# A change to a kernel

A Trainium2 kernel in Tile. Each change is traced through the code before it is run; then its result is given, and at the end why.

## The inputs

From the reference program:

~~~python
D_MODEL = 1024
BATCH = 1
SEQ = 512
DEPTH = 2
SB_HEADS = 4
SB_HEAD_DIM = 64
Q_BLOCK = 128
RET_HEADS = 4
RET_QK_DIM = 64
RET_V_DIM = 128
RET_CHUNK = 128
ROPE_BASE = 10000.0
POOL_GROUPS = 4
POOL_GROUP_DIM = 64
POOL_WINDOWS = (2, 4, 8, 16)
N_BRANCHES = 3
D_FF = 2816
EPS = 1e-6
SB_W = SB_HEADS * SB_HEAD_DIM
RET_QK_W = RET_HEADS * RET_QK_DIM
RET_V_W = RET_HEADS * RET_V_DIM
POOL_W = POOL_GROUPS * POOL_GROUP_DIM
SPLITS = (SB_W, SB_W, SB_W, RET_QK_W, RET_QK_W, RET_V_W, RET_V_W, POOL_W, N_BRANCHES * D_MODEL)
D_IN = SB_W * 3 + RET_QK_W * 2 + RET_V_W * 2 + POOL_W + N_BRANCHES * D_MODEL
kernel_name = "hybrid_sb_retention_pool_macaron"
_drawn_inputs = setup_inputs
def setup_inputs(seed: int = 0) -> dict:
    key = jax.random.key(seed)
    ks = jax.random.split(key, 20)
    def w(k, shape, fan_in):
        return jax.random.normal(k, shape, jnp.float32) * (fan_in ** -0.5)
    def gain(k, shape):
        return 1.0 + 0.02 * jax.random.normal(k, shape, jnp.float32)
    return {
        "x": jax.random.normal(ks[0], (BATCH, SEQ, D_MODEL), jnp.float32),
        "g_ffn1": gain(ks[1], (DEPTH, D_MODEL)),
        "w1_ffn1": w(ks[2], (DEPTH, D_MODEL, D_FF), D_MODEL),
        "w3_ffn1": w(ks[3], (DEPTH, D_MODEL, D_FF), D_MODEL),
        "w2_ffn1": w(ks[4], (DEPTH, D_FF, D_MODEL), D_FF),
        "g_mix": gain(ks[5], (DEPTH, D_MODEL)),
        "w_in": w(ks[6], (DEPTH, D_MODEL, D_IN), D_MODEL),
        "w_branch_sb": w(ks[7], (DEPTH, SB_W, D_MODEL), SB_W),
        "w_branch_ret": w(ks[8], (DEPTH, RET_V_W, D_MODEL), RET_V_W),
        "w_branch_pool": w(ks[9], (DEPTH, POOL_W, D_MODEL), POOL_W),
        "w_pool": w(ks[10], (DEPTH, POOL_GROUPS, POOL_GROUP_DIM, POOL_GROUP_DIM), POOL_GROUP_DIM),
        "pool_scale": gain(ks[11], (DEPTH, POOL_W)),
        "w_out": w(ks[12], (DEPTH, D_MODEL, D_MODEL), D_MODEL),
        "g_ffn2": gain(ks[13], (DEPTH, D_MODEL)),
        "w1_ffn2": w(ks[14], (DEPTH, D_MODEL, D_FF), D_MODEL),
        "w3_ffn2": w(ks[15], (DEPTH, D_MODEL, D_FF), D_MODEL),
        "w2_ffn2": w(ks[16], (DEPTH, D_FF, D_MODEL), D_FF),
        "g_final": gain(ks[17], (D_MODEL,)),
    }
def setup_inputs(seed=0):
    import zlib
    import numpy as np
    out = dict(_drawn_inputs(seed))
    spreads = {}
    factors = {'g_ffn1': 4.123, 'pool_scale': 20.561, 'g_ffn2': 30.424, 'g_final': 23.808, 'g_mix': 3.659}
    for name, (base, spread) in spreads.items():
        noise = np.random.default_rng([zlib.crc32(name.encode()), seed]).standard_normal(out[name].shape)
        drawn = base * np.exp(spread * noise) if base else spread * noise
        out[name] = __import__('jax').numpy.asarray(drawn.astype(out[name].dtype))
    for name, factor in factors.items():
        out[name] = (out[name] * factor).astype(out[name].dtype)
    return out
~~~

## The kernel

This version passes the check below. Parts that the changes do not touch are left out, as marked.

~~~python
from contextlib import ExitStack
import numpy as np
import concourse.bass as bass
import concourse.tile as tile
from concourse import mybir
from concourse._compat import with_exitstack
F32 = mybir.dt.float32
F32R = mybir.dt.float32r
AF = mybir.ActivationFunctionType
ALU = mybir.AluOpType
PSUM = bass.MemoryType.PSUM
P = 128
D = 1024
S = 512
L = 2
DFF = 2816
EPS = 1e-6
KD = D // P
KF = DFF // P
NB = S // P
HD = 64
NH = 4
WINDOWS = (2, 4, 8, 16)
QUADS = KF // 2
GROUPS = (range(0, 6), range(6, QUADS))
PIECE = 8
N_TABLES = 6
class Trunk:
    def __init__(self, ctx, tc, a):
        self.nc, self.tc, self.a = tc.nc, tc, a
        pool = lambda name, bufs, **k: ctx.enter_context(tc.tile_pool(name=name, bufs=bufs, **k))
        self.const = pool("const", 1)
        self.whi = pool("whi", 3)
        self.wlo = pool("wlo", 3)
        self.raw = pool("raw", 4)
        self.sums_of = pool("sums_of", 3)
        self.cc = pool("cc", 1)
        self.big = pool("big", 31)
        self.sc = pool("sc", 8)
        self.nrm = pool("nrm", 1)
        self.ps = pool("ps", 8, space=PSUM)
        self.n = 0
    def nm(self, s):
        self.n += 1
        return f"{s}_{self.n}"
    def sb(self, pool, dt=F32, w=S):
        return pool.tile([P, w], dt, tag=pool.name, name=self.nm(pool.name))
    def pair(self, dt=F32):
        return self.big.tile([P, 2, S], dt, tag="big", name=self.nm("big"))
    def acc(self, tag="ps"):
        return self.ps.tile([P, S], F32, tag=tag, bufs={"ps": 3, "po": 1}[tag], name=self.nm(tag))
    def acc2(self):
        return self.ps.tile([P, 2, S], F32, tag="mx", bufs=2, name=self.nm("mx"))
    def unit(self, src, n):
        nc = self.nc
        if self.ready:
            out, self.ready = self.ready, None
            return out
        return self.in_parts(self.load(src, n), n)
    def load(self, src, n=8 * P):
        raw = self.raw.tile([P, 8 * P], F32, tag="raw", name=self.nm("raw"))
        self.nc.sync.dma_start(raw[:, :n], src)
        return raw
    def in_parts(self, w, n=8 * P):
        hi = self.whi.tile([P, 8 * P], F32R, tag="whi", name=self.nm("whi"))
        lo = self.wlo.tile([P, 8 * P], F32R, tag="wlo", name=self.nm("wlo"))
        self.split(hi[:, :n], lo[:, :n], w[:, :n])
        return hi, lo
    def split(self, hi, lo, src):
        self.nc.scalar.copy(hi, src)
        self.nc.vector.tensor_sub(lo, src, hi.bitcast(F32))
    def parts(self, src):
        t, n = self.pair(F32R), src.shape[1]
        self.split(t[:, 0, :n], t[:, 1, :n], src)
        return t[:, 0, :n], t[:, 1, :n]
    def mm3(self, out, w, x, first, last):
        mm = self.nc.tensor.matmul
        mm(out, w[0], x[0], start=first, stop=False)
        mm(out, w[0], x[1], start=False, stop=False)
        mm(out, w[1], x[0], start=False, stop=last)
    def pin(self, instruction):
        self.tc.keep_in_program_order(instruction)
    def table_set(self, name):
        self.pin(self.nc.scalar.preload_act_table_set(name))
    def setup(self):
        nc, a, c = self.nc, self.a, self.const
        self.table_set("silu_and_others")
        self.x = c.tile([P, KD, S], F32, name="x")
        self.xp = [None] * KD
        self.gains = c.tile([P, 7, KD], F32, name="gains")
        nc.scalar.dma_start(self.gains[:], a["gains"])
        self.ready = self.start()
        self.ones = c.tile([P, P], F32, name="ones")
        nc.vector.memset(self.ones[:], 1.0)
        self.ones_r = c.tile([P, P], F32R, name="ones_r")
        nc.vector.tensor_copy(self.ones_r[:], self.ones[:])
        self.eps = c.tile([P, 1], F32, name="eps")
        nc.vector.memset(self.eps[:], EPS)
    def constants(self):
        nc, a, c = self.nc, self.a, self.const
        self.pscale = c.tile([P, L, 2], F32, name="pscale")
        self.misc = c.tile([P, 2, 17], F32, name="misc")
        t = self.sb(self.sc)
        for dst, src in ((self.pscale[:], "pscale"), (self.misc[:], "misc"), (t[:, :P], "ntri")):
            self.pin(nc.scalar.dma_start(dst, a[src]))
        nc.vector.memset(t[:, P : 2 * P], -1.0)
        self.ntri = c.tile([P, P], F32R, name="ntri")
        nc.vector.tensor_copy(self.ntri[:], t[:, :P])
        self.nones = c.tile([P, P], F32R, name="nones")
        nc.vector.tensor_copy(self.nones[:], t[:, P : 2 * P])
    def start(self):
        nc, a = self.nc, self.a
        raw = self.raw.tile([P, 8 * P], F32, tag="raw", name=self.nm("raw"))
        hi = self.whi.tile([P, 8 * P], F32R, tag="whi", name=self.nm("whi"))
        lo = self.wlo.tile([P, 8 * P], F32R, tag="wlo", name=self.nm("wlo"))
        cuts, step = (0, 2, 8), (1, 2)
        for i in range(2):
            w = slice(cuts[i] * P, cuts[i + 1] * P)
            nc.sync.dma_start(raw[:, w], a["up_ffn1"][0, 0, 0][:, w])
            for k in range(cuts[i], cuts[i + 1], step[i]):
                ks = slice(k, k + step[i])
                nc.sync.dma_start(self.x[:, ks], a["xT"][ks].rearrange("k p s -> p k s"))
        for k in range(0, KD, 2):
            w = slice(k * P, (k + 2) * P)
            self.split(hi[:, w], lo[:, w], raw[:, w])
            for j in (k, k + 1):
                self.scale_gain(j, 0)
        return hi, lo
    def square(self, j):
        nc = self.nc
        if j == 0:
            self.sumsq = self.nrm.tile([P, S], F32, tag="sumsq", name=self.nm("sumsq"))
            self.pin(nc.scalar.activation(self.sumsq[:], self.x[:, 0], AF.Square))
        else:
            sq = self.sb(self.sc)
            self.pin(nc.scalar.activation(sq[:], self.x[:, j], AF.Square))
            nc.vector.tensor_add(self.sumsq[:], self.sumsq[:], sq[:])
    def scale_gain(self, j, i):
        nc = self.nc
        g = self.gains[:, i, j : j + 1]
        t = self.pair(F32R)
        hi, lo = self.xp[j] = t[:, 0], t[:, 1]
        nc.scalar.activation(hi, self.x[:, j], AF.Copy, scale=g)
        nc.vector.scalar_tensor_tensor(lo, self.x[:, j], g, hi.bitcast(F32), ALU.mult, ALU.subtract)
    def feed(self, j, i):
        self.scale_gain(j, i)
        self.square(j)
    def sums(self, out, parts):
        for i, part in enumerate(parts):
            self.nc.tensor.matmul(out, self.ones_r[:], part[:], start=i == 0, stop=i == 1)
    def norm(self, tokens=False):
        nc = self.nc
        parts = self.sb(self.sc, F32R), self.sb(self.sc, F32R)
        self.split(parts[0][:], parts[1][:], self.sumsq[:])
        def factor(out, ps):
            nc.scalar.activation(out, ps, AF.Sqrt, bias=self.eps[:], scale=1.0 / D)
            nc.vector.reciprocal(out, out)
        if tokens:
            ps = self.acc()
            for b in range(NB):
                for i, part in enumerate(parts):
                    nc.tensor.matmul(
                        ps[:, 2 * b : 2 * b + 2], part[:, b * P : (b + 1) * P], self.ones_r[:, :2],
                        start=i == 0, stop=i == 1,
                    )
            self.rst = self.nrm.tile([P, 2 * NB], F32, tag="rst", name=self.nm("rst"))
            factor(self.rst[:], ps[:, : 2 * NB])
        ps = self.acc()
        self.sums(ps[:], parts)
        self.rs = self.nrm.tile([P, S], F32, tag="rs", name=self.nm("rs"))
        factor(self.rs[:], ps[:])
    def project(self, out, src):
        w = self.unit(src, 8 * P)
        for k in range(KD):
            ks = slice(k * P, (k + 1) * P)
            self.mm3(out, (w[0][:, ks], w[1][:, ks]), self.xp[k], k == 0, k == KD - 1)
            if k == KD // 2 - 1:
                yield
    def plain(self, l, which, q, between):
        nc = self.nc
        up = self.a[f"up_{which}"][l, q]
        hs = self.pair(F32R), self.pair(F32R)
        for n in range(2):
            p = self.acc2()
            for half in range(2):
                w = self.unit(up[2 * half + n], 8 * P)
                for i in range(2):
                    for k in range(4):
                        s = slice((4 * i + k) * P, (4 * i + k + 1) * P)
                        self.mm3(
                            p[:, i], (w[0][:, s], w[1][:, s]), self.xp[4 * half + k],
                            half == 0 and k == 0, half == 1 and k == 3,
                        )
            if n == 0:
                between()
            t = self.sb(self.sc)
            u = self.sb(self.sc)
            nc.vector.tensor_mul(t[:], p[:, 0], self.rs[:])
            nc.scalar.activation(t[:], t[:], AF.Silu)
            nc.vector.tensor_mul(u[:], p[:, 1], self.rs[:])
            nc.vector.tensor_mul(t[:], u[:], t[:])
            self.split(hs[0][:, n], hs[1][:, n], t[:])
        return hs
    def x_parts(self, i):
        nc = self.nc
        half = S // 2
        xn = [self.pair() for _ in range(4)]
        for j in range(KD):
            g = self.gains[:, i, j : j + 1]
            nc.vector.scalar_tensor_tensor(xn[j // 2][:, j % 2], self.x[:, j], g, self.rs[:], ALU.mult, ALU.mult)
        out = {}
        def part(name, j, src):
            t = self.pair(F32R)
            hi, lo = (t[:, n].rearrange("p (a s) -> p a s", a=2) for n in range(2))
            self.split(hi, lo, src)
            out.setdefault(name, []).extend((hi[:, n], lo[:, n]) for n in range(2))
        sums = []
        for j in range(2):
            a11, a21, a12, a22 = (xn[n][:, :, c * half : (c + 1) * half] for n in (j, j + 2) for c in range(2))
            s = [self.sb(self.sc).rearrange("p (a s) -> p a s", a=2) for _ in range(4)]
            q, s2, s3, s4 = s
            nc.vector.tensor_sub(q, a22, a21)
            nc.vector.scalar_tensor_tensor(s2, q, -1.0, a11, ALU.mult, ALU.subtract)
            part("a11", j, a11)
            part("s2", j, s2)
            part("a12", j, a12)
            nc.vector.tensor_sub(s3, a11, a21)
            part("s3", j, s3)
            part("q", j, q)
            part("a22", j, a22)
            nc.vector.scalar_tensor_tensor(s4, s2, -1.0, a12, ALU.mult, ALU.subtract)
            part("s4", j, s4)
        return out
    def product(self, out, w, x, first):
        mm = self.nc.tensor.matmul
        for i in range(2):
            for k in range(4):
                s = slice((4 * i + k) * P, (4 * i + k + 1) * P)
                for j, (a, b) in enumerate(((0, 0), (0, 1), (1, 0))):
                    mm(
                        out[:, i], w[a][:, s], x[k][b], start=first and i + k + j == 0, stop=True,
                        skip_group_check=True,
                    )
    def seven(self, l, which, q, x):
        nc = self.nc
        up = self.a[f"up_{which}"][l, q]
        b11, b12 = self.load(up[0]), self.load(up[1])
        b22, b21 = self.load(up[3]), self.load(up[2])
        by_w = lambda ap: ap.rearrange("p (w s) -> p w s", w=2)
        a = by_w(self.acc()[:])
        be = self.acc2()
        b, e = by_w(be[:, 0]), by_w(be[:, 1])
        v1, u2, u3 = (by_w(self.sb(self.sc)[:]) for _ in range(3))
        cc = self.cc.tile([P, 2, 4, S // 2], F32, tag="cc", name=self.nm("cc"))
        def total(x, y):
            t = self.sb(self.sums_of, w=8 * P)
            nc.vector.tensor_add(t[:], x[:], y[:])
            return t
        self.product(a, self.in_parts(b11), x["a11"], True)
        nc.scalar.copy(v1, a)
        t1 = total(b11, b12)
        t2 = total(t1, b22)
        self.product(b, self.in_parts(t2), x["s2"], True)
        nc.vector.tensor_add(u2, b, v1)
        self.product(a, self.in_parts(b21), x["a12"], False)
        nc.scalar.activation(cc[:, 0, 0], a[:, 0], AF.Silu)
        nc.scalar.copy(cc[:, 1, 0], a[:, 1])
        t3 = total(b12, b22)
        self.product(b, self.in_parts(t3), x["s3"], False)
        nc.vector.tensor_add(u3, b, v1)
        self.product(e, self.in_parts(t1), x["q"], True)
        nc.vector.scalar_tensor_tensor(cc[:, :, 3], e, -1.0, u3, ALU.mult, ALU.subtract)
        t4 = total(t2, b21)
        self.product(b, self.in_parts(t4), x["a22"], False)
        nc.vector.tensor_add(cc[:, :, 1], b, v1)
        self.product(e, self.in_parts(b22), x["s4"], False)
        nc.vector.scalar_tensor_tensor(cc[:, :, 2], e, -1.0, u2, ALU.mult, ALU.subtract)
        nc.scalar.activation(cc[:, 0, 1:], cc[:, 0, 1:], AF.Silu)
        nc.vector.tensor_mul(cc[:, 0], cc[:, 0], cc[:, 1])
        hs = self.pair(F32R), self.pair(F32R)
        flat = cc[:, 0].rearrange("p c s -> p (c s)")
        self.split(hs[0].rearrange("p a s -> p (a s)"), hs[1].rearrange("p a s -> p (a s)"), flat)
        return hs
    def ffn(self, l, which, nxt):
        def between():
            if nxt == 1:
                for k in range(KD):
                    self.square(k)
            self.norm()
            if nxt == 1:
                self.constants()
        x = None
        for g, quads in enumerate(GROUPS):
            hs = []
            for q in quads:
                if q == 0:
                    h = self.plain(l, which, q, between)
                    x = self.x_parts(nxt - 1)
                else:
                    h = self.seven(l, which, q, x)
                hs.extend((h[0][:, n], h[1][:, n]) for n in range(2))
            final = g == len(GROUPS) - 1
            if final and nxt == 6:
                return hs
            for d in range(KD):
                ps = self.acc()
                self.down(ps[:], self.w2(l, which, d, g), hs, slice(0, S))
                self.residual(d, ps[:], slice(0, S))
                if final:
                    self.feed(d, nxt)
    def w2(self, l, which, d, g):
        for k in range(2 * GROUPS[g].start, 2 * GROUPS[g].stop, PIECE):
            n = min(PIECE, 2 * GROUPS[g].stop - k)
            yield n, self.unit(self.a[f"w2_{which}"][l, d][:, k * P : (k + n) * P], n * P)
    def down(self, out, ws, hs, t, hook=None):
        k = 0
        for n, w in ws:
            for i in range(n):
                s = slice(i * P, (i + 1) * P)
                self.mm3(out, (w[0][:, s], w[1][:, s]), (hs[k][0][:, t], hs[k][1][:, t]), k == 0, k == len(hs) - 1)
                k += 1
            if hook and k == PIECE:
                hook()
    def residual(self, d, ps, t):
        x = self.x[:, d, t]
        self.nc.vector.scalar_tensor_tensor(x, ps, 0.5, x, ALU.mult, ALU.add)
    def last(self, l, which, hs, out):
        nc = self.nc
        for d in range(KD - 1):
            ps = self.acc()
            self.down(ps[:], self.w2(l, which, d, 1), hs, slice(0, S))
            self.residual(d, ps[:], slice(0, S))
            self.square(d)
        ws = list(self.w2(l, which, KD - 1, 1))
        self.table_set("sqrt_and_others")
        sums = self.acc2()
        half = S // 2
        cols = [slice(0, half), slice(half, S)]
        rs = [None, None]
        def factor(i):
            sq = self.sb(self.sc)
            nc.scalar.activation(sq[:, :half], self.x[:, KD - 1, cols[i]], AF.Square)
            nc.tensor.matmul(sums[:, i, :half], self.ones[:], self.sumsq[:, cols[i]], start=True, stop=False)
            nc.tensor.matmul(sums[:, i, :half], self.ones[:], sq[:, :half], start=False, stop=True)
            rs[i] = self.sb(self.sc)
            nc.scalar.activation(rs[i][:, :half], sums[:, i, :half], AF.Sqrt, bias=self.eps[:], scale=1.0 / D)
            nc.vector.reciprocal(rs[i][:, :half], rs[i][:, :half])
        def results(i):
            for k in range(0, KD, 2):
                y = self.pair()
                for j in range(2):
                    g, x, r = self.gains[:, 6, k + j : k + j + 1], self.x[:, k + j, cols[i]], rs[i][:, :half]
                    o = y[:, j, :half]
                    if k + j in (2, 3, 4):
                        nc.scalar.activation(o, x, AF.Copy, scale=g)
                        nc.gpsimd.tensor_mul(o, o, r)
                    else:
                        nc.vector.scalar_tensor_tensor(o, x, g, r, ALU.mult, ALU.mult)
                (nc.sync if k % 4 else nc.scalar).dma_start(
                    out[k : k + 2, :, cols[i]].rearrange("k p s -> p k s"), y[:, :, :half]
                )
        for i in range(2):
            ps = self.acc()
            self.down(ps[:, :half], ws, hs, cols[i], hook=(lambda: factor(0)) if i else None)
            if i:
                results(0)
            self.residual(KD - 1, ps[:, :half], cols[i])
        factor(1)
        results(1)
    def scaled(self, out, ps, factor=None):
        if factor is None:
            self.nc.vector.tensor_mul(out, ps, self.rs[:])
        else:
            self.nc.vector.scalar_tensor_tensor(out, ps, factor, self.rs[:], ALU.mult, ALU.mult)
    def values(self, src, dst, parts):
        nc = self.nc
        ws = [self.unit(src[:, i * 8 * P : (i + 1) * 8 * P], 8 * P) for i in range(2)]
        out = [self.pair(F32R if parts else F32).rearrange("p a (b n) -> p (a b) n", b=2) for _ in range(1 + parts)]
        for b in range(NB):
            ps = self.acc()
            for k in range(KD):
                w, ks = ws[k // 4], slice((k % 4) * 256, (k % 4 + 1) * 256)
                t = slice(b * P, (b + 1) * P)
                self.mm3(
                    ps[:, :256], [p[:, t] for p in self.xp[k]], (w[0][:, ks], w[1][:, ks]),
                    k == 0, k == KD - 1,
                )
            r = self.rst[:, 2 * b : 2 * b + 1]
            nc.scalar.activation(out[0][:, b], ps[:, :256], AF.Copy, scale=r)
            if parts:
                nc.vector.scalar_tensor_tensor(
                    out[1][:, b], ps[:, :256], r, out[0][:, b].bitcast(F32), ALU.mult, ALU.subtract
                )
            if b == NB - 1:
                dst.append(out)
            yield
    def stacked(self, dst, t, twice, tables=None):
        nc = self.nc
        if tables:
            sw = self.sb(self.sc)
            for i in range(4):
                nc.sync.dma_start(sw[32 * i : 32 * i + 32, :], t[32 * (i ^ 1) : 32 * (i ^ 1) + 32, :])
            nc.vector.tensor_mul(t[:], t[:], tables[0])
            yield
            yield
            nc.vector.tensor_mul(sw[:], sw[:], tables[1])
            nc.vector.tensor_add(t[:], t[:], sw[:])
        both = [self.sb(self.sc) for _ in range(2)]
        for h in range(2):
            for i in range(2):
                nc.sync.dma_start(both[h][i * HD : (i + 1) * HD], t[h * HD : (h + 1) * HD])
        yield
        yield
        if twice:
            for b in both:
                dst.append(self.parts(b[:]))
        else:
            o = self.pair(F32R)
            low = slice(HD, P)
            for h, b in enumerate(both):
                nc.scalar.copy(o[:, h], b[:])
                nc.vector.tensor_sub(o[low, h], b[low], o[low, h].bitcast(F32))
                dst.append(o[:, h])
        yield
    def scores(self, out, q, k, jb, base, first=True):
        for i, part in enumerate(q):
            self.nc.tensor.matmul(
                out, k[:, jb * P : (jb + 1) * P], part[:, base:], start=first and i == 0, stop=True,
                skip_group_check=True,
            )
    def stick_breaking(self, q, k, v, ys):
        nc = self.nc
        mm = nc.tensor.matmul
        half = S // 2
        steps = [(c, g) for c in range(2) for g in (2, 1, 0)]
        zs, sps, ws, total, later, po = {}, {}, {}, {}, {}, {}
        out = self.cc.tile([P, 2, 2, S], F32R, tag="cc", name=self.nm("cc"))
        def mask(t, n, base):
            nc.gpsimd.affine_select(
                t[:, :, :n], t[:, :, :n], pattern=[[0, 2], [1, n]], compare_op=ALU.is_gt, fill=0.0, base=base,
                channel_multiplier=-1,
            )
        def masked(t, g):
            if g < 2:
                mask(t, P, 0)
            else:
                mask(t[:, :, :half], half, -P)
                mask(t[:, :, half:], P, 0)
        def first(c, g):
            n = S - (g % 2) * P
            z = zs[c, g] = self.acc2()
            for h in range(2):
                if g < 2:
                    self.scores(z[:, h, :n], q[2 * c + h], k[2 * c + h], g, g * P)
                else:
                    self.scores(z[:, h, :half], q[2 * c + h], k[2 * c + h], 3, half)
                    self.scores(z[:, h, half:], q[2 * c + h], k[2 * c + h], 2, half, False)
            t, hi, lo = self.pair(), self.pair(F32R), self.pair(F32R)
            nc.scalar.activation(t[:, :, :n], z[:, :, :n], AF.Abs)
            nc.scalar.activation(t[:, :, :n], t[:, :, :n], AF.Exp, scale=-1.0)
            nc.scalar.activation(t[:, :, :n], t[:, :, :n], AF.Ln, bias=1.0)
            nc.vector.scalar_tensor_tensor(t[:, :, :n], z[:, :, :n], 0.0, t[:, :, :n], ALU.max, ALU.add)
            masked(t, g)
            if g == 2:
                a = total[c] = self.sb(self.sc).rearrange("p (a n) -> p a n", a=2)
                b = self.pair(F32R)
                nc.vector.tensor_add(a, t[:, :, :half], t[:, :, half:])
                self.split(b[:, :, :half], b[:, :, half:], a)
                later[c, 1] = [b[:, :, :half], b[:, :, half:]]
            self.split(hi[:, :, :n], lo[:, :, :n], t[:, :, :n])
            sps[c, g] = [hi[:, :, :n], lo[:, :, :n]]
            if g == 2:
                later[c, 2] = [hi[:, :, :half], lo[:, :, :half]]
            elif g == 1:
                nc.vector.tensor_add(t[:, :, P:n], t[:, :, P:n], total[c])
                b = [self.pair(F32R) for _ in range(2)]
                later[c, 0] = [b[0][:, :, :n], b[1][:, :, :n]]
                self.split(*later[c, 0], t[:, :, :n])
        def second(c, g):
            n = S - (g % 2) * P
            z = zs.pop((c, g))
            for h in range(2):
                for w, parts in ((self.ntri, sps[c, g]), (self.nones, later[c, g])):
                    for part in parts:
                        x = part[:, h]
                        mm(z[:, h, n - x.shape[1] : n], w[:], x, start=False, stop=True, skip_group_check=True)
            del sps[c, g], later[c, g]
            w = ws[c, g] = self.pair()
            nc.scalar.activation(w[:, :, :n], z[:, :, :n], AF.Exp)
            masked(w, g)
        def third(c, g):
            if g == 2:
                po[c] = self.acc("po")
            w = ws.pop((c, g))
            for jb, start in ((3, P), (2, half)) if g == 2 else ((g, 0),):
                cols = slice(start, start + S - jb * P)
                for h in range(2):
                    r = slice(h * HD, (h + 1) * HD)
                    mm(
                        po[c][r, jb * P :], v[:, jb, (2 * c + h) * HD : (2 * c + h + 1) * HD], w[:, h, cols],
                        start=jb == 3, stop=True, skip_group_check=True,
                    )
            if g == 0:
# ... lines 504 to 510 left out
    def retention(self, h, decay, q, k, v, g, ys):
        nc = self.nc
        half = S // 2
        y = self.acc("po")
        def values(jb, st, base):
            e = slice((h % 2) * P, (h % 2 + 1) * P)
            self.mm3(y[:, base:], [p[:, jb, e] for p in v], st, jb == 0, jb == NB - 1)
# ... lines 518 to 544 left out
        parts = self.sb(self.sc, F32R), self.sb(self.sc, F32R)
# ... lines 546 to 553 left out
    def pool_mixer(self, l, c, u):
# ... lines 555 to 560 left out
        rows, m, sums = slice(0, P), 1, u
# ... lines 562 to 573 left out
        ps = self.acc2()[:, 0]
# ... lines 575 to 579 left out
        return y[:, 0], y[:, 1]
    def mixers(self, l, nxt):
        nc, a = self.nc, self.a
        qc, vs, gates = a["w_qc"][l], a["w_v"][l], a["w_gate"][l]
        scale = HD**-0.5
# ... lines 585 to 587 left out
        def load_tables(n):
            while len(tables) < n:
                t = self.sb(self.sums_of, w=2 * S).rearrange("p (a s) -> p a s", a=2)
                for j in range(2):
                    nc.scalar.dma_start(t[:, j], a["tables"][len(tables)])
                    tables.append(t[:, j])
        def projected(src, use):
            ps = self.acc()
            yield from self.project(ps[:], src)
            use(ps[:])
            yield
        def chunk(dst, src):
            def use(ps):
                i = len(dst) % 2
                if i == 0:
                    pairs.append(self.pair())
                dst.append(pairs[-1][:, i])
                self.scaled(dst[-1], ps)
            return projected(src, use)
        def heads(dst, ps, factor, twice, rotary):
            t = self.sb(self.sc)
            self.scaled(t[:], ps, factor)
            pending.append(self.stacked(dst, t, twice, tables if rotary else None))
        def stacked(dst, src, factor, twice, rotary=False):
            return projected(src, lambda ps: heads(dst, ps, factor, twice, rotary))
        def first():
            ps = self.acc2()
            yield from self.project(ps[:, 0], qc[0])
            yield from self.project(ps[:, 1], qc[2])
            self.norm(tokens=True)
            heads(q, ps[:, 0], scale, True, False)
            heads(k, ps[:, 1], None, False, False)
            yield from self.values(vs[0], v, False)
            yield from stacked(q, qc[1], scale, True)
# ... lines 622 to 635 left out
        def chain():
            self.table_set("natural_log_exp_and_others")
            for _ in self.stick_breaking(q, k, v[0][0], ys):
                yield 4
            for c in range(2):
                yp.append(self.pool_mixer(l, c, u[c]))
                yield 1
            for t in g:
                nc.scalar.activation(t, t, AF.Silu)
            for h in range(NH):
                for _ in self.retention(h, tables[2 + h], rq[h], rk[h], rv[h // 2], g[h], yr):
                    yield 1
        def run(work, n):
            for _ in range(n):
                if next(work, "end") == "end":
                    return
                for p in list(pending):
                    if next(p, "end") == "end":
                        pending.remove(p)
# ... lines 655 to 677 left out
        for d in range(KD):
# ... lines 679 to 684 left out
            self.feed(d, nxt)
    def run(self, out):
        nc = self.nc
        self.setup()
        for l in range(L):
            self.ffn(l, "ffn1", 3 * l + 1)
            self.mixers(l, 3 * l + 2)
            hs = self.ffn(l, "ffn2", 3 * l + 3)
        self.last(L - 1, "ffn2", hs, out)
@with_exitstack
def trunk_kernel(ctx: ExitStack, tc: tile.TileContext, args: dict, out: bass.AP):
    Trunk(ctx, tc, args).run(out)
def _chunks(w, n=P):
    l, k, m = w.shape
    w = w.reshape(l, k // P, P, m // n, n).transpose(0, 3, 2, 1, 4)
    return np.ascontiguousarray(w).reshape(l, m // n, P, k // P * n)
def _quads(*ws):
    w = np.stack(ws).reshape(2, L, 2, KD // 2, P, QUADS, 2, P)
    return np.ascontiguousarray(w.transpose(1, 5, 2, 6, 4, 0, 3, 7)).reshape(L, QUADS, 4, P, 8 * P)
def _per_partition(v):
    v = v.reshape(*v.shape[:-1], v.shape[-1] // P, P)
    return np.ascontiguousarray(np.moveaxis(v, -1, 0))
def _constants():
    half = HD // 2
# ... lines 709 to 712 left out
    tables = [np.tile(cos, (4, 1)), np.tile(np.concatenate([-sin, sin]), (2, 1))]
# ... lines 714 to 723 left out
def kernel(**inputs):
# ... lines 725 to 729 left out
    for which in ("ffn1", "ffn2"):
# ... lines 731 to 737 left out
    gate = w_in[:, :, 2560:].reshape(L, D, 3, KD, P).transpose(0, 1, 3, 2, 4)
# ... lines 739 to 746 left out
    args = {
        n: nc.dram_tensor(f"in_{n}", v.shape, mybir.dt.from_np(v.dtype), kind="ExternalInput").ap()
        for n, v in arrays.items()
    }
    out = nc.dram_tensor("out", (KD, P, S), F32, kind="ExternalOutput").ap()
# ... lines 752 to 757 left out
~~~

## The check

Each version is built for the chip and then run in the instruction-level simulator with its race detector on. The run must end, and the outputs must be finite and agree with the reference within bounds. A version can fail by a data race, a semaphore race, a deadlock, NaN or inf, wrong values, a read of memory that it has not written, or a refusal by the build. The simulator fills memory that was never written with NaN and refuses most reads of bytes that still belong to an earlier tile. Tile gives a tile its slot at its first write; tiles of one tag take their slots in the order in which the code first writes them, while other ready work may be reordered; a deadlock over slots is found when the kernel is built.

## Change 1, to the kernel above

~~~diff
--- before.py
+++ after.py
@@ -24,18 +24,23 @@
 QUADS = KF // 2
 GROUPS = (range(0, 6), range(6, QUADS))
 PIECE = 8
+PLAIN = 2
+AHEAD = 3
 N_TABLES = 6
+class Step:
+    def __init__(self, pe, split=None, sums=None, posts=()):
+        self.pe, self.split, self.sums, self.posts = pe, split, sums, list(posts)
 class Trunk:
     def __init__(self, ctx, tc, a):
         self.nc, self.tc, self.a = tc.nc, tc, a
         pool = lambda name, bufs, **k: ctx.enter_context(tc.tile_pool(name=name, bufs=bufs, **k))
         self.const = pool("const", 1)
-        self.whi = pool("whi", 3)
-        self.wlo = pool("wlo", 3)
+        self.whi = pool("whi", 4)
+        self.wlo = pool("wlo", 4)
         self.raw = pool("raw", 4)
         self.sums_of = pool("sums_of", 3)
         self.cc = pool("cc", 1)
-        self.big = pool("big", 31)
+        self.big = pool("big", 29)
         self.sc = pool("sc", 8)
         self.nrm = pool("nrm", 1)
         self.ps = pool("ps", 8, space=PSUM)
@@ -176,61 +181,99 @@
             self.mm3(out, (w[0][:, ks], w[1][:, ks]), self.xp[k], k == 0, k == KD - 1)
             if k == KD // 2 - 1:
                 yield
-    def plain(self, l, which, q, between):
+    def pipeline(self, steps):
+        n, due = len(steps), {}
+        def sums(i):
+            if i < n and steps[i].sums:
+                steps[i].sums()
+        def split(i):
+            if i < n and steps[i].split:
+                steps[i].split()
+        for i in range(AHEAD):
+            sums(i)
+            split(i)
+        sums(AHEAD)
+        i = 0
+        while i < n or due:
+            if i < n:
+                steps[i].pe()
+                for later, f in steps[i].posts:
+                    due.setdefault(i + later, []).append(f)
+            for f in due.pop(i, ()):
+                f()
+            sums(i + AHEAD + 1)
+            split(i + AHEAD)
+            i += 1
+    def plain(self, l, which, q, hs):
         nc = self.nc
         up = self.a[f"up_{which}"][l, q]
-        hs = self.pair(F32R), self.pair(F32R)
+        st = {}
         for n in range(2):
-            p = self.acc2()
             for half in range(2):
-                w = self.unit(up[2 * half + n], 8 * P)
-                for i in range(2):
-                    for k in range(4):
-                        s = slice((4 * i + k) * P, (4 * i + k + 1) * P)
-                        self.mm3(
-                            p[:, i], (w[0][:, s], w[1][:, s]), self.xp[4 * half + k],
-                            half == 0 and k == 0, half == 1 and k == 3,
-                        )
-            if n == 0:
-                between()
-            t = self.sb(self.sc)
-            u = self.sb(self.sc)
-            nc.vector.tensor_mul(t[:], p[:, 0], self.rs[:])
-            nc.scalar.activation(t[:], t[:], AF.Silu)
-            nc.vector.tensor_mul(u[:], p[:, 1], self.rs[:])
-            nc.vector.tensor_mul(t[:], u[:], t[:])
-            self.split(hs[0][:, n], hs[1][:, n], t[:])
-        return hs
-    def x_parts(self, i):
+                def split(n=n, half=half):
+                    st[n, half] = self.unit(up[2 * half + n], 8 * P)
+                def pe(n=n, half=half):
+                    if half == 0:
+                        st[n] = self.acc2()
+                    w = st.pop((n, half))
+                    for i in range(2):
+                        for k in range(4):
+                            s = slice((4 * i + k) * P, (4 * i + k + 1) * P)
+                            self.mm3(
+                                st[n][:, i], (w[0][:, s], w[1][:, s]), self.xp[4 * half + k],
+                                half == 0 and k == 0, half == 1 and k == 3,
+                            )
+                def scale(n=n):
+                    p = st.pop(n)
+                    t, u = st["t", n], st["u", n] = self.sb(self.sc), self.sb(self.sc)
+                    nc.vector.tensor_mul(t[:], p[:, 0], self.rs[:])
+                    nc.scalar.activation(t[:], t[:], AF.Silu)
+                    nc.vector.tensor_mul(u[:], p[:, 1], self.rs[:])
+                def gate(n=n):
+                    t, u = st.pop(("t", n)), st.pop(("u", n))
+                    nc.vector.tensor_mul(t[:], u[:], t[:])
+                    h = self.pair(F32R)
+                    self.split(h[:, 0], h[:, 1], t[:])
+                    hs.append((h[:, 0], h[:, 1]))
+                yield Step(pe, split, posts=[(1, scale), (2, gate)] if half else ())
+    def x_parts(self, i, out):
         nc = self.nc
         half = S // 2
-        xn = [self.pair() for _ in range(4)]
-        for j in range(KD):
-            g = self.gains[:, i, j : j + 1]
-            nc.vector.scalar_tensor_tensor(xn[j // 2][:, j % 2], self.x[:, j], g, self.rs[:], ALU.mult, ALU.mult)
-        out = {}
-        def part(name, j, src):
+        def part(name, src):
             t = self.pair(F32R)
             hi, lo = (t[:, n].rearrange("p (a s) -> p a s", a=2) for n in range(2))
             self.split(hi, lo, src)
             out.setdefault(name, []).extend((hi[:, n], lo[:, n]) for n in range(2))
-        sums = []
         for j in range(2):
-            a11, a21, a12, a22 = (xn[n][:, :, c * half : (c + 1) * half] for n in (j, j + 2) for c in range(2))
-            s = [self.sb(self.sc).rearrange("p (a s) -> p a s", a=2) for _ in range(4)]
-            q, s2, s3, s4 = s
+            if j == 0:
+                xn = self.cc.tile([P, 4, S], F32, tag="cc", name=self.nm("cc"))
+                low, high = xn[:, :2], xn[:, 2:]
+            else:
+                low, high = self.pair(), self.pair()
+            for t, k in ((low, 2 * j), (high, 2 * j + 4)):
+                for n in range(2):
+                    g = self.gains[:, i, k + n : k + n + 1]
+                    nc.vector.scalar_tensor_tensor(t[:, n], self.x[:, k + n], g, self.rs[:], ALU.mult, ALU.mult)
+                yield
+            a11, a21, a12, a22 = (t[:, :, c * half : (c + 1) * half] for t in (low, high) for c in range(2))
+            q, s2, s3, s4 = (self.sb(self.sc).rearrange("p (a s) -> p a s", a=2) for _ in range(4))
+            part("a11", a11)
             nc.vector.tensor_sub(q, a22, a21)
+            yield
             nc.vector.scalar_tensor_tensor(s2, q, -1.0, a11, ALU.mult, ALU.subtract)
-            part("a11", j, a11)
-            part("s2", j, s2)
-            part("a12", j, a12)
+            part("a12", a12)
+            yield
+            part("s2", s2)
             nc.vector.tensor_sub(s3, a11, a21)
-            part("s3", j, s3)
-            part("q", j, q)
-            part("a22", j, a22)
+            yield
+            part("q", q)
             nc.vector.scalar_tensor_tensor(s4, s2, -1.0, a12, ALU.mult, ALU.subtract)
-            part("s4", j, s4)
-        return out
+            yield
+            part("s3", s3)
+            part("a22", a22)
+            yield
+            part("s4", s4)
+            yield
     def product(self, out, w, x, first):
         mm = self.nc.tensor.matmul
         for i in range(2):
@@ -241,73 +284,129 @@
                         out[:, i], w[a][:, s], x[k][b], start=first and i + k + j == 0, stop=True,
                         skip_group_check=True,
                     )
-    def seven(self, l, which, q, x):
+    def seven(self, l, which, q, x, hs):
         nc = self.nc
         up = self.a[f"up_{which}"][l, q]
-        b11, b12 = self.load(up[0]), self.load(up[1])
-        b22, b21 = self.load(up[3]), self.load(up[2])
         by_w = lambda ap: ap.rearrange("p (w s) -> p w s", w=2)
-        a = by_w(self.acc()[:])
-        be = self.acc2()
-        b, e = by_w(be[:, 0]), by_w(be[:, 1])
-        v1, u2, u3 = (by_w(self.sb(self.sc)[:]) for _ in range(3))
-        cc = self.cc.tile([P, 2, 4, S // 2], F32, tag="cc", name=self.nm("cc"))
-        def total(x, y):
-            t = self.sb(self.sums_of, w=8 * P)
-            nc.vector.tensor_add(t[:], x[:], y[:])
-            return t
-        self.product(a, self.in_parts(b11), x["a11"], True)
-        nc.scalar.copy(v1, a)
-        t1 = total(b11, b12)
-        t2 = total(t1, b22)
-        self.product(b, self.in_parts(t2), x["s2"], True)
-        nc.vector.tensor_add(u2, b, v1)
-        self.product(a, self.in_parts(b21), x["a12"], False)
-        nc.scalar.activation(cc[:, 0, 0], a[:, 0], AF.Silu)
-        nc.scalar.copy(cc[:, 1, 0], a[:, 1])
-        t3 = total(b12, b22)
-        self.product(b, self.in_parts(t3), x["s3"], False)
-        nc.vector.tensor_add(u3, b, v1)
-        self.product(e, self.in_parts(t1), x["q"], True)
-        nc.vector.scalar_tensor_tensor(cc[:, :, 3], e, -1.0, u3, ALU.mult, ALU.subtract)
-        t4 = total(t2, b21)
-        self.product(b, self.in_parts(t4), x["a22"], False)
-        nc.vector.tensor_add(cc[:, :, 1], b, v1)
-        self.product(e, self.in_parts(b22), x["s4"], False)
-        nc.vector.scalar_tensor_tensor(cc[:, :, 2], e, -1.0, u2, ALU.mult, ALU.subtract)
-        nc.scalar.activation(cc[:, 0, 1:], cc[:, 0, 1:], AF.Silu)
-        nc.vector.tensor_mul(cc[:, 0], cc[:, 0], cc[:, 1])
-        hs = self.pair(F32R), self.pair(F32R)
-        flat = cc[:, 0].rearrange("p c s -> p (c s)")
-        self.split(hs[0].rearrange("p a s -> p (a s)"), hs[1].rearrange("p a s -> p (a s)"), flat)
-        return hs
+        st = {}
+        def total(name, x, y):
+            t = st[name] = self.sb(self.sums_of, w=8 * P)
+            nc.vector.tensor_add(t[:], st[x][:], st[y][:])
+        def loads():
+            for name, n in (("b11", 0), ("b12", 1), ("b22", 3), ("b21", 2)):
+                st[name] = self.load(up[n])
+            st["cc"] = None
+        def t12():
+            total("t1", "b11", "b12")
+            total("t2", "t1", "b22")
+        def bank(name):
+            if name == "a":
+                st["a"] = by_w(self.acc()[:])
+            elif name == "b":
+                be = self.acc2()
+                st["b"], st["e"] = by_w(be[:, 0]), by_w(be[:, 1])
+        def small(name):
+            st[name] = by_w(self.sb(self.sc)[:])
+            return st[name]
+        def cc():
+            if st["cc"] is None:
+                st["cc"] = self.cc.tile([P, 2, 4, S // 2], F32, tag="cc", name=self.nm("cc"))
+            return st["cc"]
+        def v1():
+            nc.scalar.copy(small("v1"), st["a"])
+        def u2():
+            nc.vector.tensor_add(small("u2"), st["b"], st["v1"])
+        def c11():
+            nc.scalar.activation(cc()[:, 0, 0], st["a"][:, 0], AF.Silu)
+            nc.scalar.copy(cc()[:, 1, 0], st["a"][:, 1])
+        def u3():
+            nc.vector.tensor_add(small("u3"), st["b"], st["v1"])
+        def c22():
+            nc.vector.scalar_tensor_tensor(cc()[:, :, 3], st["e"], -1.0, st["u3"], ALU.mult, ALU.subtract)
+        def c21():
+            nc.vector.tensor_add(cc()[:, :, 1], st["b"], st["v1"])
+        def c12():
+            nc.vector.scalar_tensor_tensor(cc()[:, :, 2], st["e"], -1.0, st["u2"], ALU.mult, ALU.subtract)
+            nc.scalar.activation(cc()[:, 0, 1:], cc()[:, 0, 1:], AF.Silu)
+        def gate():
+            c = cc()
+            nc.vector.tensor_mul(c[:, 0], c[:, 0], c[:, 1])
+            h = st["h"] = self.pair(F32R), self.pair(F32R)
+            nc.scalar.copy(h[0].rearrange("p a s -> p (a s)"), c[:, 0].rearrange("p c s -> p (c s)"))
+        def rest():
+            h = [t.rearrange("p a s -> p (a s)") for t in st["h"]]
+            nc.vector.tensor_sub(h[1], cc()[:, 0].rearrange("p c s -> p (c s)"), h[0].bitcast(F32))
+            hs.extend((st["h"][0][:, n], st["h"][1][:, n]) for n in range(2))
+        for name, sums, out, part, first, posts in (
+            ("b11", loads, "a", "a11", True, [(1, v1)]),
+            ("t2", t12, "b", "s2", True, [(1, u2)]),
+            ("b21", None, "a", "a12", False, [(1, c11)]),
+            ("t3", lambda: total("t3", "b12", "b22"), "b", "s3", False, [(1, u3)]),
+            ("t1", None, "e", "q", True, [(1, c22)]),
+            ("t4", lambda: total("t4", "t2", "b21"), "b", "a22", False, [(1, c21)]),
+            ("b22", None, "e", "s4", False, [(1, c12), (2, gate), (3, rest)]),
+        ):
+            def split(name=name):
+                st["w", name] = self.in_parts(st[name])
+            def pe(name=name, out=out, part=part, first=first):
+                if first:
+                    bank(out)
+                self.product(st[out], st.pop(("w", name)), x[part], first)
+            yield Step(pe, split, sums, posts)
     def ffn(self, l, which, nxt):
-        def between():
-            if nxt == 1:
+        i = nxt - 1
+        x, steps, hs = {}, [], []
+        parts = self.x_parts(i, x)
+        def run(n):
+            for _ in range(n):
+                next(parts, None)
+        def norm():
+            if i == 0:
                 for k in range(KD):
                     self.square(k)
             self.norm()
-            if nxt == 1:
+            if i == 0:
                 self.constants()
-        x = None
         for g, quads in enumerate(GROUPS):
-            hs = []
+            group = []
+            hs.append(group)
             for q in quads:
-                if q == 0:
-                    h = self.plain(l, which, q, between)
-                    x = self.x_parts(nxt - 1)
-                else:
-                    h = self.seven(l, which, q, x)
-                hs.extend((h[0][:, n], h[1][:, n]) for n in range(2))
-            final = g == len(GROUPS) - 1
-            if final and nxt == 6:
-                return hs
-            for d in range(KD):
-                ps = self.acc()
-                self.down(ps[:], self.w2(l, which, d, g), hs, slice(0, S))
-                self.residual(d, ps[:], slice(0, S))
-                if final:
+                steps += self.plain(l, which, q, group) if q < PLAIN else self.seven(l, which, q, x, group)
+            if g < len(GROUPS) - 1 or nxt < 6:
+                down = [list(self.down_steps(l, which, d, g, group, nxt)) for d in range(KD)]
+                steps += [s[0] for s in down[:3]] + [s[1] for s in down[:3]]
+                steps += [x for s in down[3:] for x in s]
+        at = 1 if i == 0 else 0
+        steps[at].posts.insert(0, (0, norm))
+        left = 16
+        for k in range(at + 1, 4 * PLAIN):
+            n = -(-left // (4 * PLAIN - k))
+            steps[k].posts.append((0, lambda n=n: run(n)))
+            left -= n
+        with self.tc.manual_schedule(engines={mybir.EngineType.PE, mybir.EngineType.DVE, mybir.EngineType.Activation}):
+            self.pipeline(steps)
+        return hs[-1]
+    def down_steps(self, l, which, d, g, hs, nxt):
+        group = range(2 * GROUPS[g].start, 2 * GROUPS[g].stop)
+        st = {}
+        for k0 in range(0, len(group), PIECE):
+            n = min(PIECE, len(group) - k0)
+            def split(k0=k0, n=n):
+                k = group[k0]
+                st[k0] = self.unit(self.a[f"w2_{which}"][l, d][:, k * P : (k + n) * P], n * P)
+            def pe(k0=k0, n=n):
+                if k0 == 0:
+                    st["ps"] = self.acc()
+                w = st.pop(k0)
+                for i in range(n):
+                    s = slice(i * P, (i + 1) * P)
+                    k = k0 + i
+                    self.mm3(st["ps"][:], (w[0][:, s], w[1][:, s]), hs[k], k == 0, k == len(group) - 1)
+            def result():
+                self.residual(d, st["ps"][:], slice(0, S))
+                if g == len(GROUPS) - 1:
                     self.feed(d, nxt)
+            yield Step(pe, split, posts=[(1, result)] if k0 + n == len(group) else ())
     def w2(self, l, which, d, g):
         for k in range(2 * GROUPS[g].start, 2 * GROUPS[g].stop, PIECE):
             n = min(PIECE, 2 * GROUPS[g].stop - k)
~~~

### Trace

1. Hunks in order.
- Constants `PLAIN = 2`, `AHEAD = 3`, and a `Step` class holding pe, split, sums and posts.
- Pools: `whi` and `wlo` go from 3 to 4, `big` from 31 to 29. `raw` stays 4, `sums_of` 3, `cc` 1, `sc` 8. PSUM tags stay `ps` 3, `po` 1, `mx` 2.
- `pipeline` is new and issues sums, split, pe and posts at offsets.
- `plain` becomes a generator of 4 steps with one `big` pair per n.
- `x_parts` becomes a generator whose j = 0 operands sit in the `cc` tag.
- `seven` becomes 7 steps, with four `raw` tiles loaded in its first `sums`.
- `ffn` builds one step list and runs it under `manual_schedule` for PE, DVE and Activation. `down_steps` replaces the `down` loop there, with the first three d interleaved.

2. Space. `whi` and `wlo` each gain one 4096-byte tile, +8192. `big` loses two pairs of 2×512×4 = 4096, −8192. The new `cc` tile [P, 4, 512] F32 is 8192 bytes, equal to [P, 2, 4, 256] F32. The net is zero bytes, so SBUF is no tighter than in the passing kernel.

3. Does `rs` exist before its readers? With i == 0, `norm` is a post at offset 0 on step 1; otherwise on step 0. `scale` for n = 0 is posted by step 1 with offset 1, so it runs in iteration 2. The first `x_parts` run is on step `at + 1`. Both follow `norm`, so `rs` is written first.

4. Do the x parts exist before `seven`? One j has 2 yields in the scaling loop and 6 after, so 16 in all. With at = 0, steps 1..7 run 3, 3, 2, 2, 2, 2, 2 = 16. With at = 1, steps 2..7 run 3, 3, 3, 3, 2, 2 = 16. Quad 2 starts at step 8, and `product(..., x["a11"])` there finds all seven names with 4 entries each.

5. Are `hs` entries present for `down_steps`? Let the last b22 be step E. `rest` runs in iteration E+3, after that step's pe. Steps E+1..E+3 are the three first pieces and use `hs[0..7]`. Step E+4 uses `hs[8..]`, appended by then. Group 0 has 12 entries (pieces 8 and 4) and group 1 has 10 (pieces 8 and 2). `hs[k]` is a pair of parts, which also fits `last`.

6. PSUM `ps`, 3 slots. d = 0, 1, 2 open three accumulators in separate banks. d = 3 first writes at E+7; `result` of d = 0 was posted from E+4 into E+5. The slot is free in program order. The `a` bank's last reader, `c11`, lies far earlier.

7. `cc`, 1 slot. With a quad starting at B, c11 runs in iteration B+3. The previous quad's `rest` runs at (B−1)+3 = B+2. The reader precedes the new writer. The x_parts use of `cc` ends by step 7, before c11 of quad 2 at iteration 11.

8. `big`, 29 slots. At the end of the plain part: 8 `xp`, up to 4 `h`, 14 x-part pairs and 2 `low`/`high`, at most 28. Later there are 14 + 12 = 26. During the final feed, 10 + 8 are needed. This closes within 29.

9. `raw`, 4 slots, within a run of sevens. In iteration B+3, `sums(B+7)` issues the next quad's four loads, then `split(B+6)` reads the current b22. Three slots are free (b11, b12 and b21 had their last reads at B−3, B−1 and B+2). The fourth load waits on b22. Is that a cycle? The waiting DMA is on the sync queue, and the split of b22 does not depend on it, so the split can go on and free the slot.

10. `raw` at the change from plain to seven. Prologue: sums and split of 0..2, then `sums(3)`. Iteration i then ends with
`sums(i + AHEAD + 1)` and `split(i + AHEAD)`.
- i = 3: `sums(7)` is empty; `split(6)` calls `unit`, which loads one raw tile and splits it.
- i = 4: `sums(8)` is quad 2's `loads`: `for name, n in (("b11", 0), ("b12", 1), ("b22", 3), ("b21", 2)): st[name] = self.load(up[n])`. These are four first writes in tag `raw`, taking all four slots as the earlier plain tiles are released.
- i = 4, next: `split(7)` is plain q = 1, n = 1, half = 1. `self.ready` was used by step 0 at most, so `return self.in_parts(self.load(src, n), n)` runs. This is a fifth raw tile, call it R.

11. Who can free a slot for R? First writes in one tag follow the code, so R cannot be placed before b11, b12, b22 and b21. Their readers are:
- b11: `total("t1", ...)` from `sums(9)` and `in_parts` in `split(8)`, both in iteration 5.
- b12: t1, then t3 from `sums(11)` in iteration 7.
- b22: t2, t3 and `split(14)`.
- b21: t4 from `sums(13)` and `split(10)`.

Every one comes in iteration 5 or later, so none can finish before `split(8)` at the earliest.

12. Can `split(8)` overtake `split(7)`? The Activation stream holds `nc.scalar.copy(hi, src)` of `split(7)`, reading R, ahead of the copy of `split(8)`, and `manual_schedule` names that engine. Even with reordering allowed, both copies are first writes of tag `whi`, so the hi tile of `split(7)` must come first. The fourth `whi` slot does not help, because the block is the order and not the count.

The cycle is: R's DMA waits for b11's release; that waits for the copy in `split(8)`; that waits behind the copy in `split(7)`; that waits for R's data. DVE is also stuck, since `tensor_sub` of `split(7)` reads R and its hi.

13. Is the removed code different? There, `plain` finished all its `unit` calls before `seven` issued four loads, so no unit load sat between the loads and the split of b11. The same bad pattern returns where group 0's down steps meet quad 6: `sums(B)` loads four, then `split(B−1)` calls `unit` for the last down piece.

14. Weighing. Shapes, parts, PSUM and `cc` order hold up. The fifth raw tile of iteration 4 needs a slot that only later work in the same ordered streams can free. This does not depend on timing and arises in the very first `ffn`. The forecast is a deadlock over slots, found as the kernel is built.

Verdict before the run: it deadlocks (chance of passing: 4 in 100).

### Result

The version deadlocked.

~~~text
DeadlockException: Deadlock detected!
Tile raw_69_402 (needed by I-403, InstDMACopy from kernel.py::67) is waiting for a slot of tag 'raw' of pool 'raw' (bufs=4); all of that tag's slots are held by raw_65_394, raw_66_396, raw_67_398, raw_68_400.
If the tiles on a line above must be live at the same time, raise bufs= for their tag or give some of them another tag.
  line 851, in kernel: with tile.TileContext(nc) as tc:
~~~

## Trying a fix

Steps 10 to 12 found it: `raw_69_402` is tile R, its DMA I-403 is the load in `split(7)`, and `raw_65_394` to `raw_68_400` are b11, b12, b22 and b21. The repair must issue that split before the next step's loads; step 13's second meeting needs the same.

~~~diff
--- before.py
+++ after.py
@@ -202,6 +202,6 @@
             for f in due.pop(i, ()):
                 f()
+            split(i + AHEAD)
             sums(i + AHEAD + 1)
-            split(i + AHEAD)
             i += 1
     def plain(self, l, which, q, hs):
~~~

Each split still follows its own sums, issued one iteration earlier. For a seven at B, `split(B - 1)` now takes and reads its raw tile before the four loads, also after down steps and after another seven. The slots of `sums_of` close too: t4 follows the split of t3. The main risk is `big` at 29, whose peak in the partly unprinted mixers cannot be counted; the ffn needs at most 28. Chance of passing: 82 in 100.

The patched version passed the check.

One clause of the try is too wide: after another seven, `split(B - 1)` takes no new raw tile and only reads b22, which was loaded earlier.

The pass confirms that the build now finds slots in every tag and that the results agree, the mixers with `big` at 29 included. The patched version was not run on a chip. The patch cures the fault for the check and adds no wait beyond code order. It gives up asking for a quad's four loads ahead of the preceding step's load; all lookaheads stay. One hunk mends both meetings of steps 10 and 13, and no other place needs it.

## Why change 1 failed

The deciding rule is the stated slot rule, by which first writes of one tag keep code order, together with the program order on the engines that `manual_schedule` names. Applied to `raw`, the slot rule keeps R behind b11, b12, b22 and b21; program order on the engines that `manual_schedule` names puts the readers of those four behind the readers of R, and the two together close the cycle. Where all slots of its tag are held, a tile can get its slot only if the last uses of some holder can run without waiting for that tile, or for anything that must come after its readers. Before the change, `plain` made all its `unit` calls before `seven` issued its four loads, and t1, t2 and the split of b11 followed at once.

On a chip. The build stops while the instructions are being ordered, so no program exists and nothing reaches a chip.

The trace in hindsight. Steps 10 to 12 decided it, and the message confirms them.

Step 9 is false in one number: "b12 and b21 had their last reads at B−3, B−1 and B+2". The last read of b21 is t4 in `sums(B+5)`, which runs in iteration B+1. Its conclusion still holds.

The second place in step 13, at quad 6, follows from the same code, but the failing build stopped before it. The patched version keeps the slot counts and post offsets of steps 6 to 8, so its pass supports them. Step 8 counted `big` only in the ffn. The use of that tag in the mixers lies partly in left-out lines, and only the pass of the patched version covers it. Steps 10 to 12 did not rest on left-out lines.

To carry over. When a software pipeline issues two kinds of load into one tag at different lookaheads, list the first writes at the boundary between step kinds. Check that no load needs a slot whose holder is released only by work that must come after the readers of that load, by the order of an engine or by the first-write order of another tag. A load that stands ahead of its holder's last reader is harmless where that reader does not wait for the load, as in step 9.
